# A change to a kernel

A Trainium2 kernel in Tile. Each change is traced through the code before it is run; then its result is given, and at the end why.

## The inputs

From the reference program:

~~~python
D_MODEL = 1024
BATCH = 1
SEQ = 1024
DEPTH = 1
GRID_W = 64
CTX_LEN = 256
D_MIX = D_MODEL
SSD_WIDTH = D_MIX // 2
SSD_HEADDIM = 64
SSD_HEADS = SSD_WIDTH // SSD_HEADDIM
SSD_GROUPS = 2
HEADS_PER_GROUP = SSD_HEADS // SSD_GROUPS
SSD_STATE = 128
SSD_CONV = 3
SSD_CHUNK = 128
XBC_WIDTH = SSD_WIDTH + 2 * SSD_GROUPS * SSD_STATE
FNET_WIDTH = D_MIX // 4
FNET_GROUPS = 4
FNET_GDIM = FNET_WIDTH // FNET_GROUPS
POOL_WINDOWS = (2, 4, 8, 16)
POOL_WIDTH = D_MIX // 4
POOL_GDIM = POOL_WIDTH // len(POOL_WINDOWS)
D_FF = 256 * ((8 * D_MODEL // 3 + 255) // 256)
FFN_CONV = 3
OFF_Z = 0
OFF_XBC = OFF_Z + SSD_WIDTH
OFF_DT = OFF_XBC + XBC_WIDTH
OFF_FNET = OFF_DT + 2 * SSD_HEADS
OFF_POOL = OFF_FNET + FNET_WIDTH
N_IN = OFF_POOL + POOL_WIDTH
ALPHA = (2.0 * DEPTH) ** 0.25
BETA = (8.0 * DEPTH) ** -0.25
EPS = 1e-6
kernel_name = "hybrid_ssd_fourier_pool_convffn_prefix"
~~~

The reference program's inputs, by name, type and shape:

~~~text
x: float32 [1, 1024, 1024]
c: float32 [1, 1024]
ctx: float32 [1, 256, 1024]
c_ctx: float32 [1024]
w_ada: float32 [1, 1024, 6144]
b_ada: float32 [1, 6144]
w_in: float32 [1, 1024, 2064]
ssd_conv_w: float32 [1, 3, 1024]
ssd_conv_b: float32 [1, 1024]
ssd_dt_bias: float32 [1, 2, 8]
ssd_a_log: float32 [1, 2, 8]
ssd_d: float32 [1, 8]
ssd_norm_w: float32 [1, 512]
fnet_w: float32 [1, 4, 64, 64]
pool_w: float32 [1, 4, 64, 64]
pool_scale: float32 [1, 256]
w_out: float32 [1, 1024, 1024]
ln1_g: float32 [1, 1024]
ln1_b: float32 [1, 1024]
ffn_w_up: float32 [1, 1024, 5632]
ffn_conv_w: float32 [1, 3, 3, 5632]
ffn_conv_b: float32 [1, 5632]
ffn_w_down: float32 [1, 2816, 1024]
ln2_g: float32 [1, 1024]
ln2_b: float32 [1, 1024]
~~~

## The kernel

This version passes the check below. Parts that the changes do not touch are left out, as marked.

~~~python
import math
from contextlib import ExitStack
import concourse.bass as bass
import concourse.tile as tile
from concourse import mybir
from concourse._compat import with_exitstack
F32 = mybir.dt.float32
F32R = mybir.dt.float32r
AF = mybir.ActivationFunctionType
ALU = mybir.AluOpType
PSUM = bass.MemoryType.PSUM
P = 128
D = 1024
T = 1024
NT = T // P
KD = D // P
NCTX = 256
DFF = 2816
NPAIR = DFF // P
ALPHA = 2.0 ** 0.25
EPS = 1e-6
def rev_ap(t, hi, n):
    a = t[:, hi : hi + 1]
    return bass.AP(a.tensor, a.offset, [list(a.ap[0]), [-1, n]])
@with_exitstack
# ... lines 26 to 30 left out
):
    nc = tc.nc
    V, S, G, TE = nc.vector, nc.scalar, nc.gpsimd, nc.tensor
    dbg = dbg or {}
    def dump(name, ap):
        if name in dbg:
            nc.sync.dma_start(dbg[name], ap)
    x, ctx_in = x[0], ctx_in[0]
    w_ada, b_ada, w_in, w_out = w_ada[0], b_ada, w_in[0], w_out[0]
    w_up, w_down = ffn_w_up[0], ffn_w_down[0]
    cp = ctx.enter_context(tc.tile_pool(name="cp", bufs=1))
    hp = ctx.enter_context(tc.tile_pool(name="hp", bufs=1))
    ps = ctx.enter_context(tc.tile_pool(name="ps", bufs=1, space=PSUM))
    sm = ctx.enter_context(tc.tile_pool(name="sm", bufs=2))
    qp = ctx.enter_context(tc.tile_pool(name="qp", bufs=1))
    slx = ExitStack()
    sl = slx.enter_context(tc.tile_pool(name="sl", bufs=1))
    def psa(name):
        return ps.tile([P, 1024], F32, tag="A", name=name, bufs=3)
    def psb(name):
        return ps.tile([P, 512], F32, tag="B", name=name, bufs=2)
    def qt(tag, name, shape=(P, 1024), dt=F32):
        return qp.tile(list(shape), dt, tag=tag, name=name)
    rings = {"raw": ("wr0", "wr1"), "W": ("W0", "W1"), "EM": ("EM0", "EM1"), "wp": ("w0", "w1")}
    turn = {}
    def ring(key, name, shape=(P, 1024), dt=F32):
        i = turn[key] = turn.get(key, -1) + 1
        return qt(rings[key][i % len(rings[key])], name, shape, dt)
    def half(tag, name, shape=(P, 512), dt=F32):
        return sl.tile(list(shape), dt, tag=tag, name=name, bufs=2)
    mat = cp.tile([P, 4, P], F32, name="mat")
    nc.sync.dma_start(mat, k_mat)
    ident, tri_f, tri_b, ones = mat[:, 0, :], mat[:, 1, :], mat[:, 2, :], mat[:, 3, :]
    prow = qt("q15", "prow", [P, P])
    V.memset(prow, 0.0)
    r0 = 0
    for src in (c, c_ctx, ssd_conv_w, ssd_conv_b, ssd_norm_w, pool_scale, b_ada[:, 0:2048]):
        v = src
        while len(v.shape) > 1 and v.shape[0] == 1:
            v = v[0]
        v = v.rearrange("t (r q) -> (t r) q", q=P) if len(v.shape) == 2 else v.rearrange("(r q) -> r q", q=P)
        n = v.shape[0]
        nc.sync.dma_start(prow[r0 : r0 + n, :], v)
        r0 += n
    tp = psb("prow_t")
    TE.transpose(tp[:, :P], prow, ident)
    col = cp.tile([P, 70], F32, name="col")
    V.tensor_copy(col, tp[:, :70])
    V.tensor_scalar(col[:, 62:70], col[:, 62:70], 1.0, None, op0=ALU.add)
    sil = cp.tile([P, KD, 32], F32, tag="sil", name="sil")
# ... lines 81 to 83 left out
    def cw(tap, tl):
        return col[:, 16 + tap * 8 + tl : 17 + tap * 8 + tl]
    def cb(tl):
        return col[:, 40 + tl : 41 + tl]
    def htile(tag, name):
        return hp.tile([P, KD, 512], F32R, tag=tag, name=name)
    def newton(r, v, n, name):
        t = sm.tile([P, n], F32, tag=f"rt{n}", name=f"{name}_t")
        V.tensor_tensor(t, r, r, op=ALU.mult)
        V.tensor_tensor(t, t, v, op=ALU.mult)
        V.tensor_scalar(t, t, -0.5, 1.5, op0=ALU.mult, op1=ALU.add)
        q = sm.tile([P, n], F32, tag=f"rq{n}", name=f"{name}_q")
        V.tensor_tensor(q, r, t, op=ALU.mult)
        return q
    def rstd(var, n, name, scale=1.0):
        v = sm.tile([P, n], F32, tag=f"rv{n}", name=f"{name}_v")
        V.tensor_scalar(v, var, scale, EPS, op0=ALU.mult, op1=ALU.add)
        s = sm.tile([P, n], F32, tag=f"rs{n}", name=f"{name}_s")
        S.activation(s, v, AF.Sqrt)
        r = sm.tile([P, n], F32, tag=f"rr{n}", name=f"{name}_r")
        V.reciprocal(r, s)
        return newton(r, v, n, name)
    def ln_stats(srcs, name):
        n = len(srcs)
        mv = sm.tile([P, n, 2], F32, tag=f"bmv{n}", name=f"{name}_mv")
        for i, src in enumerate(srcs):
            st = sm.tile([P, 2, 6], F32, tag="bst", name=f"{name}_st{i}")
            for j in range(2):
                V.bn_stats(st[:, j, :], src[:, j * 512 : (j + 1) * 512])
            V.bn_aggr(mv[:, i, :], st)
        r = rstd(mv[:, :, 1], n, name)
        nmr = sm.tile([P, n], F32, tag=f"nmr{n}", name=f"{name}_nmr")
        V.scalar_tensor_tensor(nmr, mv[:, :, 0], -1.0, r, op0=ALU.mult, op1=ALU.mult)
        return mv[:, :, 0], r, nmr
    def mod_transpose(xns, c0, name):
        n = len(xns)
        w, kk = n * P, 8 // n
        pt = psa(name)
        for k in range(kk):
            for i, xn in enumerate(xns):
                TE.transpose(pt[:, k * w + i * P : k * w + i * P + P], xn[:, (c0 + k) * P : (c0 + k + 1) * P], ident)
        return pt
    def mod_split(pt, n, c0, sc, sh, hi, lo, tmps, lo_eng):
        w, kk = n * P, 8 // n
        per = 512 // w
        for h in range(2):
            k0 = c0 + h * per
            tmp = tmps()
            a = hi(k0, k0 + per)
            for k in range(per):
                src = pt[:, (h * per + k) * w : (h * per + k + 1) * w]
                S.activation(a[:, k, :], src, AF.Identity, bias=sh(k0 + k), scale=sc(k0 + k))
                V.tensor_scalar(tmp[:, k * w : k * w + w], src, sc(k0 + k), sh(k0 + k), op0=ALU.mult, op1=ALU.add)
            lo_eng().tensor_tensor(lo(k0, k0 + per), tmp[:, 0:512].rearrange("p (k n) -> p k n", n=w), a.bitcast(F32),
                                   op=ALU.subtract)
    def cycle(*items):
        st = [-1]
        def nxt():
            st[0] += 1
            return items[st[0] % len(items)]
        return nxt
    def split(raw, hi, lo, eng=None):
        S.activation(hi, raw, AF.Identity)
        (eng or G).tensor_tensor(lo, raw, hi.bitcast(F32), op=ALU.subtract)
    ZW = 264
    def wraw(name):
        return ring("raw", name, [P, 4, ZW])
    wtags = cycle(("wh0", "wl0"), ("wh1", "wl1"))
    def wblock(c0, name, tags=None):
        raw = wraw(f"{name}_r")
        rv = raw[:].rearrange("p a b -> p (a b)")[:, 0:1024].rearrange("p (k n) -> p k n", n=P)
        nc.sync.dma_start(rv, w_in[:, c0 : c0 + P].rearrange("(k p) n -> p k n", p=P))
        th, tl = tags or wtags()
        wh, wl = qt(th, f"{name}_h", [P, KD, P], F32R), qt(tl, f"{name}_l", [P, KD, P], F32R)
        split(rv, wh[:], wl[:])
        return wh, wl
    def zload(j, q):
        raw = wraw(f"zb{j}{q}_r")
        rows = w_in[q * 512 : (q + 1) * 512, :].rearrange("(k p) n -> p k n", p=P)
        if j == 0:
            nc.sync.dma_start(raw[:, :, 0:16], rows[:, :, 1536:1552])
            nc.sync.dma_start(raw[:, :, 16:ZW], rows[:, :, 0:248])
        else:
            nc.sync.dma_start(raw, rows[:, :, 248:512])
        return raw
    def zsplit(j, q, raw, tags):
        wh, wl = qt(tags[0], f"zb{j}{q}_h", [P, 4, ZW], F32R), qt(tags[1], f"zb{j}{q}_l", [P, 4, ZW], F32R)
        split(raw[:], wh[:], wl[:])
        return wh, wl
    xr = {}
    def load_x(t):
        xr[t] = qt(f"q{t}", f"xr{t}")
        nc.sync.dma_start(xr[t], x[t * P : (t + 1) * P, :])
    wa = {}
    watag = cycle(*(f"q{i}" for i in range(8, 14)))
    def load_wa(hf, kk):
        wa[hf, kk] = qt(watag(), f"wa{hf}{kk}", [P, 2, 512])
        src = w_ada[kk * P : (kk + 1) * P, 0:2048].rearrange("p (s n) -> p s n", s=2)
        nc.sync.dma_start(wa[hf, kk], src[:, :, hf * 512 : hf * 512 + 512])
    zb = {}
    for t in range(4):
        load_x(t)
    zr = [zload(0, q) for q in range(2)]
    for kk in range(KD):
        load_wa(0, kk)
    for q in range(2):
        zb[0, q] = zsplit(0, q, zr[q], wtags())
    for kk in range(KD):
        load_wa(1, kk)
    for t in range(4, 8):
        load_x(t)
    zr = [zload(1, q) for q in range(2)]
    for q in range(2):
        zb[1, q] = zsplit(1, q, zr[q], (f"X{2 * q}", f"X{2 * q + 1}"))
    ctxr = [qt(f"q{14 + a}", f"ctxr{a}") for a in range(2)]
    for a in range(2):
        nc.sync.dma_start(ctxr[a], ctx_in[a * P : (a + 1) * P, :])
    hh = [htile("H0", "hh0"), htile("H1", "hh1")]
    hl = [htile("H2", "hl0"), htile("H3", "hl1")]
    ada1 = sl.tile([P, 2, 8, 2], F32, name="ada1")
    def ada_half(hf):
        pm = psb(f"pm{hf}")
        for kk in range(KD):
            for s in range(2):
                TE.matmul(pm[32 * s : 32 * s + 32, :], sil[:, kk, :], wa[hf, kk][:, s, :], start=kk == 0,
                          stop=kk == KD - 1)
        arow = half("xw", f"arow{hf}")
        V.tensor_copy(arow[0:64, :], pm[0:64, :])
        pcol = psb(f"pcol{hf}")
        for q in range(4):
            TE.transpose(pcol[:, q * 64 : q * 64 + 64], arow[0:64, q * P : q * P + P], ident[0:64, 0:64])
        f = slice(hf * 4, hf * 4 + 4)
        pcv = pcol[:, 0:256].rearrange("p (q s j) -> p s q j", s=2, j=32)
        bias = col[:, 54:70].rearrange("p (s f) -> p s f", s=2)[:, :, f]
        V.tensor_tensor(ada1[:, :, f, :], pcv[:, :, :, 0:2], bias.unsqueeze(3).broadcast_to([P, 2, 4, 2]), op=ALU.add)
    tmps = cycle(lambda: half("xw", "ht"), lambda: half("bc", "ht"))
    def latents(gi, c0s):
        for c0 in c0s:
            pt = mod_transpose([xr[4 * gi + i] for i in range(4)], c0, f"h{gi}_{c0}")
            mod_split(pt, 4, c0, lambda k: ada1[:, 1, k, 0:1], lambda k: ada1[:, 0, k, 0:1],
                      lambda a, b: hh[gi][:, a:b, :], lambda a, b: hl[gi][:, a:b, :], lambda: tmps()(),
                      cycle(G, V, G))
    def norm(dst, src, mu, r, nmr, i, eng):
        if eng is S:
            S.activation(dst, src, AF.Identity, bias=nmr[:, i : i + 1], scale=r[:, i : i + 1])
        else:
            eng.tensor_scalar(dst, src, mu[:, i : i + 1], r[:, i : i + 1], op0=ALU.subtract, op1=ALU.mult)
    st = ln_stats([xr[t] for t in range(4)], "ln1_0")
    for i in range(4):
        norm(xr[i], xr[i], *st, i, V)
    def d3(name):
        return sl.tile([P, 10, 16], F32, name=name)
    dtr = sl.tile([P, 10, 16], F32, tag="dtr", name="dtr")
    zs = nc.dram_tensor("z_scratch", [T, 512], F32, kind="Internal").ap()
    def dt_perm(ap):
        return ap.rearrange("p (d g h) -> p d g h", d=2, g=2)
    def dt_out(tl):
        return dtr[:, tl, :].rearrange("p (g d h) -> p d g h", d=2, g=2)
    def zmm(pt, j, t, k, first, last):
        wh, wl = zb[j, k // 4]
        ah = hh[t // 4][:, k, (t % 4) * P : (t % 4 + 1) * P]
        al = hl[t // 4][:, k, (t % 4) * P : (t % 4 + 1) * P]
        for i, (a, b) in enumerate(((ah, wh), (ah, wl), (al, wh))):
            TE.matmul(pt[:, j * 512 : j * 512 + ZW], a, b[:, k % 4, :], start=first and i == 0, stop=last and i == 2)
    def z_out(t, pt):
        V.tensor_copy(dt_out(t), dt_perm(pt[:, 0:16]))
        zst = ring("EM", f"zst{t}", [P, 512])
        S.activation(zst[:, 0:248], pt[:, 16:ZW], AF.Silu)
        S.activation(zst[:, 248:512], pt[:, 512 : 512 + ZW], AF.Silu)
        nc.sync.dma_start(zs[t * P : (t + 1) * P, :], zst)
    ada_half(0)
    latents(0, (0, 2))
    ada_half(1)
    latents(0, (4, 6))
    st = ln_stats([xr[t] for t in range(4, 8)], "ln1_1")
    for i in range(4):
        norm(xr[4 + i], xr[4 + i], *st, i, S if i % 2 else V)
    for t in range(4):
        pt = psa(f"pz{t}")
        for j in range(2):
            for k in range(KD):
                zmm(pt, j, t, k, k == 0, k == KD - 1)
        z_out(t, pt)
    latents(1, (0, 2, 4, 6))
    hch = [qt(f"q{8 + i}", f"hch{i}", [P, 4, NCTX], F32R) for i in range(2)]
    hcl = [qt(f"q{10 + i}", f"hcl{i}", [P, 4, NCTX], F32R) for i in range(2)]
    st = ln_stats([ctxr[0], ctxr[1]], "ln1_2")
    for i in range(2):
        norm(ctxr[i], ctxr[i], *st, i, S if i % 2 else V)
    adar = nc.dram_tensor("ada_scratch", [32, P], F32, kind="Internal").ap()
    aacc = {}
    ptags = [("W0", "W1", "q1", "q2", "q3")[i % 5] for i in range(10)]
    ptags += [("W0", "W1", "X0", "X1", "X2", "X3")[i % 6] for i in range(22)]
    def ada_piece(i):
        j, kk, q = i // 16, (i % 16) // 2, i % 2
        o = 2048 + j * 2048 + q * 1024
        if i % 16 < 2:
# ... lines 281 to 283 left out
        t = qt(ptags[i], f"wad{i}")
        nc.sync.dma_start(t, w_ada[kk * P : (kk + 1) * P, o : o + 1024])
        av = aacc[j, q][:]
        if i % 2:
            S.activation(t, t, AF.Identity, scale=sil[:, kk, 0:1])
            G.tensor_tensor(av, av, t, op=ALU.add)
        else:
            V.scalar_tensor_tensor(av, t, sil[:, kk, 0:1], av, op0=ALU.mult, op1=ALU.add)
    def ada_rows(j):
        pt = psb(f"pada{j}")
        arw = half("xw", f"arw{j}")
        for b in range(4):
            TE.matmul(pt[32 * b : 32 * b + 32, :], ones[:, 0:32], aacc[j, b // 2][:, (b % 2) * 512 : (b % 2) * 512 + 512],
                      start=True, stop=True)
        S.copy(arw, pt)
        for b in range(4):
            nc.sync.dma_start(adar[j * 16 + b * 4 : j * 16 + b * 4 + 4, :].rearrange("(o a) b -> o (a b)", o=1),
                              arw[32 * b : 32 * b + 1, :])
    npiece = [0]
    def pieces(n):
        for _ in range(n):
            if npiece[0] < 32:
                ada_piece(npiece[0])
                npiece[0] += 1
    for t in range(4, 8):
        pt = psa(f"pz{t}")
        for j in range(2):
            for k in range(KD):
                zmm(pt, j, t, k, k == 0, k == KD - 1)
        z_out(t, pt)
        pieces(2)
    wnext = wblock(512 + 4 * P, "wx4", ("q12", "q13"))
    for c0 in (0, 4):
        pt = mod_transpose(ctxr, c0, f"hc_{c0}")
        mod_split(pt, 2, c0, lambda k: ada1[:, 1, k, 1:2], lambda k: ada1[:, 0, k, 1:2],
                  lambda a, b: hch[a // 4][:, a % 4 : a % 4 + b - a, :], lambda a, b: hcl[a // 4][:, a % 4 : a % 4 + b - a, :],
                  lambda: tmps()(), cycle(G, V))
    def proj_feat(w, pt, mids=()):
        mids = list(mids)
        wh, wl = w
        for k in range(KD):
            for i, (a, b) in enumerate(((wh, hh), (wh, hl), (wl, hh))):
                for q in range(2):
                    TE.matmul(pt[:, q * 512 : q * 512 + 512], a[:, k, :], b[q][:, k, :],
                              start=k == 0 and i == 0, stop=k == KD - 1 and i == 2)
            if k % 2 == 1 and mids:
                for f in mids.pop(0):
                    f()
    def proj_ctx(whk, wlk, pt):
        i = 0
        for k in range(KD):
            ch_, cl_ = hch[k // 4][:, k % 4, :], hcl[k // 4][:, k % 4, :]
            for a, b in ((whk(k), ch_), (whk(k), cl_), (wlk(k), ch_)):
                TE.matmul(pt[:, 0:NCTX], a, b, start=i == 0, stop=i == 23)
                i += 1
    def dt_ctx():
        pt = psb("pdtc")
        proj_ctx(lambda k: zb[0, k // 4][0][:, k % 4, 0:P], lambda k: zb[0, k // 4][1][:, k % 4, 0:P], pt)
        dct = half("xw", "dct", [P, NCTX])
        V.tensor_copy(dct[0:16, :], pt[0:16, 0:NCTX])
        return dct
    par = sl.tile([P, 40], F32, name="par")
    nc.sync.dma_start(par[:, 0:16], ssd_dt_bias[0].rearrange("d h -> (d h)").partition_broadcast(P))
    nc.sync.dma_start(par[:, 16:32], ssd_a_log[0].rearrange("d h -> (d h)").partition_broadcast(P))
    nc.sync.dma_start(par[:, 32:40], ssd_d[0].partition_broadcast(P))
    dcol = par[:, 32:40]
    pe = sl.tile([P, 2, 17], F32, name="pe")
    nc.sync.dma_start(pe, k_pool)
    parp = sl.tile([P, 32], F32, name="parp")
# ... lines 353 to 355 left out
    def b10(ap):
        return ap.unsqueeze(1).broadcast_to([P, 10, 16])
    dtv, etot, ecs, ncs = (d3(n) for n in ("dtv", "etot", "ecs", "ncs"))
    nea = sl.tile([P, 16], F32, name="nea")
    wdec = sl.tile([P, 10, 16], F32, name="wdec")
    scr = nc.dram_tensor("cs_scratch", [P, P], F32, kind="Internal").ap()
    dts = {}
    def dsel(ap, d):
        return ap.rearrange("p (t d h) -> p t d h", d=2, h=4)[:, :, d, :]
    def dv(t, tl, d):
        return t[:, tl, :].rearrange("p (g d h) -> p g d h", g=2, d=2)[:, :, d, :]
    def decay_a(dct):
        for j in range(2):
            pt = psb(f"pdct{j}")
            TE.transpose(pt[:, 0:16], dct[0:16, j * P : (j + 1) * P], ident[0:16, 0:16])
            V.tensor_copy(dt_out(8 + j), dt_perm(pt[:, 0:16]))
        dtmp = qt("q15", "dtmp", [P, 6, 10, 16])
        dt1, dt2, dt3, dA, cs, tot = (dtmp[:, i] for i in range(6))
        V.tensor_tensor(dtr, dtr, b10(parp[:, 0:16]), op=ALU.add)
        V.tensor_scalar(dt1, dtr, -1.0, None, op0=ALU.mult)
        V.tensor_tensor(dt1, dt1, dtr, op=ALU.min)
        S.activation(dt1, dt1, AF.Exp)
        S.activation(nea, parp[:, 16:32], AF.Exp)
        V.tensor_scalar(dt2, dt1, 2.0, None, op0=ALU.add)
        V.reciprocal(dt3, dt2)
        V.tensor_tensor(dt1, dt1, dt3, op=ALU.mult)
        V.tensor_tensor(dt2, dt1, dt1, op=ALU.mult)
# ... lines 383 to 385 left out
        V.scalar_tensor_tensor(dt3, dt3, 1.0, dt1, op0=ALU.add, op1=ALU.mult)
        V.tensor_scalar(dtr, dtr, 0.0, None, op0=ALU.max)
        V.scalar_tensor_tensor(dtv, dt3, 2.0, dtr, op0=ALU.mult, op1=ALU.add)
# ... lines 389 to 391 left out
    def decay_b():
        dAf = dts["dA"].rearrange("p t n -> p (t n)")
        cs, tot = dts["cs"], dts["tot"]
        pt = psb("pcs")
        TE.matmul(pt[:, 0:160], tri_f, dAf, start=True, stop=True)
        TE.matmul(pt[:, 160:320], tri_b, dAf, start=True, stop=True)
# ... lines 398 to 405 left out
        V.tensor_tensor(wdec, tot, cs, op=ALU.subtract)
        S.activation(wdec, wdec, AF.Exp)
        V.tensor_tensor(wdec, wdec, dtv, op=ALU.mult)
        V.tensor_tensor(dv(wdec, 8, 0), dv(wdec, 8, 0), dv(etot, 9, 0), op=ALU.mult)
        V.tensor_tensor(dv(wdec, 9, 1), dv(wdec, 9, 1), dv(etot, 8, 1), op=ALU.mult)
    def decay_c():
        csf = dts["cs"].rearrange("p t n -> p (t n)")
        pt = psb("pcsT")
        TE.transpose(pt[:, 0:P], csf[:, 0:128], ident)
        csT = half("xw", "csT", [P, P])
        V.tensor_copy(csT, pt[:, 0:P])
        nc.sync.dma_start(scr, csT)
    blocks = [("B", 4), ("C", 6), ("B", 5), ("C", 7), ("x", 0), ("x", 1), ("x", 2), ("x", 3)]
    bT, cT, btok, xtok = [None] * 2, [None] * 2, [None] * 2, [None] * 4
    btc = sl.tile([P, 2, 256], F32, name="btc")
    xtc = [None]
    def xch(ch):
        return xtok[ch // 2][:, ch % 2, :]
    def conv1d(pt, n, tl, acc):
        S.activation(acc[:, 0:n], pt[:, 0:n], AF.Identity, bias=cb(tl), scale=cw(1, tl))
        V.scalar_tensor_tensor(acc[:, 1:n], pt[:, 0 : n - 1], cw(0, tl), acc[:, 1:n], op0=ALU.mult, op1=ALU.add)
        V.scalar_tensor_tensor(acc[:, 0 : n - 1], pt[:, 1:n], cw(2, tl), acc[:, 0 : n - 1], op0=ALU.mult, op1=ALU.add)
        S.activation(acc[:, 0:n], acc[:, 0:n], AF.Silu)
    def block_a(bi, w, mids):
        kind, tl = blocks[bi]
        pt = psa(f"px{tl}")
        proj_feat(w, pt, mids)
        if kind == "B":
            dst = bT[tl - 4] = qt(f"q{tl - 4}", f"bT{tl}")
        elif kind == "C":
            dst = cT[tl - 6] = qt(f"q{tl - 4}", f"cT{tl}")
        else:
            dst = qt(f"q{6 + tl % 2}", f"cv{tl}")
        acc = None
# ... lines 440 to 469 left out
    ms = nc.dram_tensor("m_scratch", [NT, P, 1024], F32, kind="Internal").ap()
    def chunk_pre(ch, g):
# ... lines 472 to 475 left out
        E, U = eu[:, 0], eu[:, 1]
        gt = sl.tile([P, 2, P], F32, tag="gt", name=f"gt{ch}{g}")
# ... lines 478 to 493 left out
        G.tensor_tensor(U, U, E, op=ALU.mult)
# ... lines 495 to 497 left out
    def pre(n):
        return [lambda a=pres.pop(0): chunk_pre(*a) for _ in range(min(n, len(pres)))]
    dct = [None]
    def dtc():
        dct[0] = dt_ctx()
# ... lines 503 to 516 left out
    ss = nc.dram_tensor("s_scratch", [NT, P, 2, 512], F32, kind="Internal").ap()
    def xweight(eng, src, tl, d, name):
        xw = half("xw", name, [P, 2, 256])
        eng.tensor_tensor(xw[:].rearrange("p g (h q) -> p g h q", q=64),
                          src.rearrange("p (g h q) -> p g h q", g=2, q=64),
                          dv(wdec, tl, d).unsqueeze(3).broadcast_to([P, 2, 4, 64]), op=ALU.mult)
        return xw
    stag = [cycle("q6", "q7"), cycle("q12", "q13")]
    state = [None, None]
    def init_state(d):
        pt = psb(f"pinit{d}")
        xw = [xweight(V if j else G, xtc[0][:, j, :], 8 + j, d, f"xwc{d}{j}") for j in range(2)]
        for g in range(2):
            for j in range(2):
                TE.matmul(pt[:, g * 256 : g * 256 + 256], btc[:, j, g * P : g * P + P], xw[j][:, g, :],
                          start=j == 0, stop=j == 1)
        state[d] = qt(stag[d](), f"st{d}_0", [P, 2, 256])
        S.copy(state[d], pt[:].rearrange("p (g n) -> p g n", g=2))
        nc.sync.dma_start(ss[7 * d][:, d, :], state[d][:].rearrange("p g n -> p (g n)"))
# ... lines 536 to 538 left out
        pt = psb(f"pst{d}_{ch}")
        for g in range(2):
            TE.matmul(pt[:, g * 256 : g * 256 + 256], btok[g][:, ch, :], xw[:, g, :], start=True, stop=True)
        dst, src = qt(stag[d](), f"st{d}_{n + 1}", [P, 2, 256]), state[d]
# ... lines 543 to 548 left out
    def steps(n):
        return [lambda: state_step(n, 0), lambda: state_step(n, 1)]
    PQW = [None]
    def four_weights():
        pq = qt("q15", "PQW", [P, 768])
        G.memset(pq, 0.0)
        PQ = pq[:, 0:512].rearrange("p (j q n) -> p j q n", j=2, q=2)
# ... lines 556 to 560 left out
        pt = psb("pPQ")
# ... lines 562 to 565 left out
        for j in range(2):
            for g in range(2):
                r = slice(g * 64, g * 64 + 64)
                V.tensor_copy(PQ[r, j, :, r], pt[r, j * 128 : j * 128 + 128].rearrange("p (q d) -> p q d", q=2))
        for gi in range(4):
            r = slice((gi % 2) * 64, (gi % 2) * 64 + 64)
            nc.sync.dma_start(pw[r, gi // 2, r], pool_w[0, gi])
        PQW[0] = (PQ, pw)
    def four_fold(j, f, tag):
# ... lines 575 to 583 left out
        ex = sm.tile([P, 4], F32, tag="fex", name=f"fex{j}")
# ... lines 585 to 589 left out
    def four_chan(j, feo, ex):
        PQ = PQW[0][0]
        ftt = qt("q6", f"ft{j}")
        ft = ftt[:].rearrange("p (n q d) -> p n q d", q=2, d=P)
        for h in range(2):
            pt = psb(f"pft{j}{h}")
            for n in range(2):
                for q in range(2):
# ... lines 598 to 600 left out
            S.copy(ftt[:, h * 512 : h * 512 + 512], pt)
        pt = psb(f"pex{j}")
        TE.matmul(pt[:, 0:2], PQ[:, j, 0, :], ex[:, 0:2], start=True, stop=True)
        yx = sm.tile([P, 3], F32, tag="fyx", name=f"fyx{j}")
# ... lines 605 to 607 left out
    def four_dft(j, y):
        ft, yx = fts[j]
        py = psa(f"py{j}")
        for nt in range(4):
            tab = ring("W", f"dft{j}{nt}", [P, 2, 512])
            nc.sync.dma_start(tab, k_dft[:, nt])
            for q in range(2):
# ... lines 615 to 617 left out
        def strided(ap, first, step, n):
            a = ap[:, first : first + 1]
            return bass.AP(a.tensor, a.offset, [list(a.ap[0]), [step, n]])
        for par_ in range(2):
            sc = yx[:, 0:1] if par_ == 0 else yx[:, 2:3]
            V.scalar_tensor_tensor(strided(y, par_, 2, 256), strided(py, par_, 2, 256), sc, strided(yo, par_, 2, 256),
                                   op0=ALU.add, op1=ALU.add)
            n = 255 if par_ == 0 else 256
            k1 = 510 if par_ == 0 else 511
            V.scalar_tensor_tensor(strided(y, 1024 - k1, 2, n), strided(py, k1, -2, n), sc, strided(yo, k1, -2, n),
                                   op0=ALU.add, op1=ALU.subtract)
        V.tensor_copy(y[:, 512:513], yx[:, 1:2])
    W = T + 32
    def proj_p(j, w, mids):
        pt = psa(f"pp{j}")
        proj_feat(w, pt, mids)
        t = qt(f"q{8 + j}", f"pT{j}", [P, W])
        G.memset(t[:, 0:16], 0.0)
        G.memset(t[:, T + 16 : W], 0.0)
        S.copy(t[:, 16 : T + 16], pt)
        return t
    def pool_sums(j, p):
        def wt(name):
            return ring("W", f"{name}_{j}", [P, W])
        s2, s4 = wt("s2"), wt("s4")
        V.tensor_tensor(s2[:, 1:W], p[:, 1:W], p[:, 0 : W - 1], op=ALU.add)
        up = slice(64, P)
        if j == 0:
            V.tensor_tensor(s4[up, 2 : W - 1], s2[up, 3:W], s2[up, 1 : W - 2], op=ALU.add)
            sums = (s2, s4)
        else:
            V.tensor_tensor(s4[:, 2 : W - 1], s2[:, 3:W], s2[:, 1 : W - 2], op=ALU.add)
            s8 = wt("s8")
# ... lines 651 to 662 left out
    def pool_mix(j, p):
        pw = PQW[0][1]
        pt = psa(f"ppool{j}")
        for q in range(2):
            TE.matmul(pt[:, q * 512 : q * 512 + 512], pw[:, j, :], p[:, 16 + q * 512 : 528 + q * 512], start=True,
                      stop=True)
        S.activation(p[:, 0:T], pt, AF.Identity, scale=col[:, 52 + j : 53 + j])
    zzt = cycle(*(["bc"]))
    yT = [None] * 4
    ytag = {2: "q0", 3: "q12", 1: "q13", 0: "q7"}
    lastc = [None]
    loads = {}
    def chunk_load(ch):
        M = ring("EM", f"M{ch}", [P, 8, P])
        nc.sync.dma_start(M[:].rearrange("p a b -> p (a b)"), ms[ch])
        st = ring("S", f"S{ch}", [P, 2, 512])
        nc.sync.dma_start(st, ss[ch])
        zz = half("bc", f"z{ch}")
        nc.sync.dma_start(zz, zs[ch * P : (ch + 1) * P, :])
        loads[ch] = M, st, zz
    rings["S"] = ("q10", "q11")
    rings["t1"] = ("q4", "q5")
    def chunk_y(ch):
        l = slice(ch * P, ch * P + P)
        xt = xch(ch)
        M, st, zz = loads[ch]
        y = half("xw", f"y{ch}")
        G.tensor_tensor(y[:].rearrange("p (h q) -> p h q", q=64), xt.rearrange("p (h q) -> p h q", q=64),
                        dcol.unsqueeze(2).broadcast_to([P, 8, 64]), op=ALU.mult)
        po = psa(f"po{ch}")
        for g in range(2):
            for d in range(2):
                TE.matmul(po[:, (g * 2 + d) * 256 : (g * 2 + d) * 256 + 256], cT[g][:, l],
                          st[:, d, g * 256 : g * 256 + 256], start=True, stop=True)
        pd = psb(f"pd{ch}")
        for i in range(8):
            TE.matmul(pd[:, i * 64 : i * 64 + 64], M[:, i, :], xt[:, i * 64 : i * 64 + 64], start=True, stop=True)
        t1 = ring("t1", f"t1_{ch}", [P, 2, 2, 256])
        V.tensor_tensor(t1[:].rearrange("p g d (h q) -> p (g d h) q", q=64), po[:].rearrange("p (a q) -> p a q", q=64),
                        ecs[:, ch, :].unsqueeze(2).broadcast_to([P, 16, 64]), op=ALU.mult)
        yv = y[:].rearrange("p (g n) -> p g n", g=2)
        V.tensor_tensor(y, y, pd, op=ALU.add)
        for d in range(2):
            G.tensor_tensor(yv, yv, t1[:, :, d, :], op=ALU.add)
        V.tensor_tensor(y, y, zz, op=ALU.mult)
        ssq = sm.tile([P, 2], F32, tag="ss", name=f"ss{ch}")
        for g in range(2):
            S.activation(zz[:, g * 256 : g * 256 + 256], y[:, g * 256 : g * 256 + 256], AF.Square,
                         accum_out=ssq[:, g : g + 1])
        v = sm.tile([P, 2], F32, tag="sv", name=f"sv{ch}")
        V.tensor_scalar(v, ssq, 1.0 / 256.0, EPS, op0=ALU.mult, op1=ALU.add)
        r = sm.tile([P, 2], F32, tag="sr", name=f"sr{ch}")
        S.activation(r, v, AF.Ln)
        S.activation(r, r, AF.Exp, scale=-0.5)
        r = newton(r, v, 2, f"ssn{ch}")
        V.tensor_tensor(yv, yv, r.unsqueeze(2).broadcast_to([P, 2, 256]), op=ALU.mult)
        return ch, y
    def chunk_out(ch, y):
        py = psb(f"pyt{ch}")
        for k in range(4):
            TE.transpose(py[:, k * P : k * P + P], y[:, k * P : k * P + P], ident)
        if yT[ch // 2] is None:
            yT[ch // 2] = qt(ytag[ch // 2], f"yT{ch // 2}", [P, 4, 256])
        V.tensor_tensor(yT[ch // 2][:, :, (ch % 2) * P : (ch % 2) * P + P], py[:].rearrange("p (k n) -> p k n", n=P),
                        col[:, 48:52].unsqueeze(2).broadcast_to([P, 4, P]), op=ALU.mult)
    def Y(i):
        def f():
            if i < NT:
                cur = chunk_y(order[i])
            if i > 0:
                chunk_out(*lastc[0])
            if i < NT:
                lastc[0] = cur
            if i + 2 < NT:
                chunk_load(order[i + 2])
        return f
# ... lines 739 to 741 left out
    w, wnext = wnext, wblock(1552 + P, "wf1")
    pf = psa("pf0")
    proj_feat(w, pf, [rest[0:1], [lambda: block_b(*prev)], [lambda: init_state(0)], [lambda: init_state(1)] + rest[1:2]])
    f0 = four_fold(0, pf, "q14")
    w, wnext = wnext, wblock(1808, "wp0")
    pf = psa("pf1")
    proj_feat(w, pf, [steps(0) + rest[2:3], steps(1), steps(2) + rest[3:], steps(3)])
    chunk_load(order[0])
# ... lines 750 to 754 left out
    pool_sums(0, p0)
    p1 = proj_p(1, wnext, [[Y(1)], [lambda: four_dft(0, f0[0])], [Y(2)], []])
    four_chan(1, *f1)
    Y(3)()
    pool_sums(1, p1)
    four_dft(1, f1[0])
    Y(4)()
    pool_mix(0, p0)
    Y(5)()
    Y(6)()
    pool_mix(1, p1)
    Y(7)()
    Y(8)()
    wotag = [("wh0", "wl0"), ("wh1", "wl1"), ("X2", "X3"), ("q6", "q15"), ("q4", "q5"), ("X0", "X1"), ("q10", "q11"),
             ("q2", "q3")]
    KO = (4, 0, 1, 2, 3, 6, 5, 7)
    rings["wraw"] = ("wr0", "wr1", "W0", "W1")
    wo = {}
    for i, k in enumerate(KO):
        raw = ring("wraw", f"wor{k}")
        nc.sync.dma_start(raw, w_out[k * P : (k + 1) * P, :])
        wo[k] = qt(wotag[i][0], f"woh{k}", dt=F32R), qt(wotag[i][1], f"wol{k}", dt=F32R)
        split(raw[:], wo[k][0][:], wo[k][1][:], V if i % 2 else G)
    yh, yl = [None, None], [None, None]
    leng = cycle(G, V)
    for q in (1, 0):
        yh[q], yl[q] = htile(f"H{q}", f"yh{q}"), htile(f"H{2 + q}", f"yl{q}")
        for pr in (2 * q, 2 * q + 1):
            s = slice((pr % 2) * 256, (pr % 2) * 256 + 256)
            split(yT[pr][:], yh[q][:, 0:4, s], yl[q][:, 0:4, s], leng())
        for i, yy in enumerate((f0[0], f1[0], p0, p1)):
            split(yy[:, q * 512 : q * 512 + 512], yh[q][:, 4 + i, :], yl[q][:, 4 + i, :], leng())
    for j in range(2):
        dump(f"yh{j}", yh[j][:].bitcast(F32)); dump(f"yl{j}", yl[j][:].bitcast(F32))
    slx.close()
    post = ctx.enter_context(tc.tile_pool(name="post", bufs=1, reuse_waits="tile"))
    g1b = qt("EM0", "g1b")
    nc.sync.dma_start(g1b, adar[0:8, :].rearrange("a b -> (a b)").partition_broadcast(P))
    lng = qt("EM1", "ln1g")
    nc.sync.dma_start(lng, ln1_g[0].partition_broadcast(P))
    lnb = post.tile([P, D], F32, tag="p1", name="ln1b")
    nc.sync.dma_start(lnb, ln1_b[0].partition_broadcast(P))
    a2r = post.tile([16, P], F32, tag="p2", name="a2r")
    nc.sync.dma_start(a2r, adar[8:24, :])
    xatag = ("q7", "q13", "q9", "q8", "q1", "q14", "q12", "q0")
    xa = [None] * NT
    xnc = cycle(lambda n: qt("W0", n), lambda n: qt("W1", n), lambda n: post.tile([P, D], F32, tag="p0", name=n))
    def out_mm(pt, t, k, first, last):
        q = t // 4
        a = yh[q][:, k, (t % 4) * P : (t % 4 + 1) * P]
        b = yl[q][:, k, (t % 4) * P : (t % 4 + 1) * P]
        for i, (u, v) in enumerate(((a, wo[k][0]), (a, wo[k][1]), (b, wo[k][0]))):
            for nb in range(2):
                TE.matmul(pt[:, nb * 512 : nb * 512 + 512], u, v[:, nb * 512 : nb * 512 + 512],
                          start=first and i == 0, stop=last and i == 2)
    def out_tiles(ts):
        for t in ts:
            xa[t] = qt(xatag[t], f"xa{t}")
            nc.sync.dma_start(xa[t], x[t * P : (t + 1) * P, :])
        pts = [psa(f"pout{t}") for t in ts]
        for i, k in enumerate(KO):
            for t, pt in zip(ts, pts):
                out_mm(pt, t, k, i == 0, i == KD - 1)
        for t, pt in zip(ts, pts):
            z = xnc()(f"z{t}")
            V.tensor_tensor(z, pt, g1b, op=ALU.mult)
            V.scalar_tensor_tensor(xa[t], xa[t], ALPHA, z, op0=ALU.mult, op1=ALU.add)
    def post1(ts):
        st = ln_stats([xa[t] for t in ts], f"pn1_{ts[0]}")
        for i, t in enumerate(ts):
            norm(xa[t], xa[t], *st, i, S)
            G.tensor_tensor(xa[t], xa[t], lng, op=ALU.mult)
            (G if i == 0 else V).tensor_tensor(xa[t], xa[t], lnb, op=ALU.add)
        st = ln_stats([xa[t] for t in ts], f"ln2_{ts[0]}")
        xns = []
        for i, t in enumerate(ts):
            xn = xnc()(f"xn{t}")
            norm(xn, xa[t], *st, i, S)
            xns.append(xn)
        return xns
    h2h, h2l = [None, None], [None, None]
    rings["ht2"] = ("wr0", "wr1")
    def post2(ts, xns):
        q = ts[0] // 4
        if h2h[q] is None:
            h2h[q], h2l[q] = htile(f"H{q}", f"h2h{q}"), htile(f"H{2 + q}", f"h2l{q}")
        o = (min(ts) % 4) * P
        xs = [xn for _, xn in sorted(zip(ts, xns), key=lambda a: a[0])]
        for c0 in (0, 4):
            pt = mod_transpose(xs, c0, f"h2_{ts[0]}_{c0}")
            mod_split(pt, 2, c0, lambda k: ada2[:, 8 + k : 9 + k], lambda k: ada2[:, k : k + 1],
                      lambda a, b: h2h[q][:, a:b, o : o + 2 * P], lambda a, b: h2l[q][:, a:b, o : o + 2 * P],
                      lambda: ring("ht2", "h2t"), lambda: G)
    out_tiles((7, 6, 5))
    n76 = post1((7, 6))
    pt = psb("pa2")
    TE.transpose(pt[:, 0:16], a2r, ident[0:16, 0:16])
    ada2 = cp.tile([P, 16], F32, name="ada2")
    V.tensor_copy(ada2[:, 0:8], pt[:, 0:8])
    V.tensor_scalar(ada2[:, 8:16], pt[:, 8:16], 1.0, None, op0=ALU.add)
    out_tiles((4,))
    n54 = post1((5, 4))
    out_tiles((3,))
    post2((7, 6), n76)
    out_tiles((2,))
    n32 = post1((3, 2))
    post2((5, 4), n54)
    out_tiles((1, 0))
    n10 = post1((1, 0))
    post2((3, 2), n32)
    NCT = 2 * NPAIR
    chan = [(n // 2) + (n % 2) * NPAIR for n in range(NCT)]
    utags = cycle(("wh0", "wl0"), ("wh1", "wl1"))
    def up_weights(n):
        ct = chan[n]
        raw = ring("ht2", f"wur{ct}", [P, KD, P])
        nc.sync.dma_start(raw, w_up[:, ct * P : (ct + 1) * P].rearrange("(k p) n -> p k n", p=P))
        th, tl = utags()
        wh, wl = qt(th, f"wuh{ct}", [P, KD, P], F32R), qt(tl, f"wul{ct}", [P, KD, P], F32R)
        split(raw[:], wh[:], wl[:])
        return wh, wl
    cvtag = cycle("p0", "p1", "p2")
    def cvt(name, shape=(P, T)):
        return post.tile(list(shape), F32, tag=cvtag(), name=name)
    ffc = cp.tile([P, 440], F32, tag="sil", name="ffc")
    ffr = post.tile([110, 4, P], F32, tag="p2", name="ffr")
# ... lines 881 to 885 left out
    g2b = post.tile([P, D], F32, tag="p3", name="g2b")
    nc.sync.dma_start(g2b, adar[24:32, :].rearrange("a b -> (a b)").partition_broadcast(P))
    taps = [(dy, dx) for dy in (-1, 0, 1) for dx in (-1, 0, 1) if (dy, dx) != (0, 0)]
    units = []
    seen = set()
    def down_unit(u):
        group, t, nb = u
        pt = psb(f"pdn{group[0][0]}_{t}_{nb}")
        n = 3 * len(group)
        i = 0
        s = slice(nb * 512, nb * 512 + 512)
        for _, gh, gl, wh, wl in group:
# ... lines 898 to 901 left out
        if (t, nb) in seen:
            V.tensor_tensor(xa[t][:, s], xa[t][:, s], pt, op=ALU.add)
        else:
            V.scalar_tensor_tensor(xa[t][:, s], xa[t][:, s], ALPHA, pt, op0=ALU.mult, op1=ALU.add)
            seen.add((t, nb))
    def conv2d(pt, ct, parts=1):
# ... lines 908 to 911 left out
        for h in range(parts):
# ... lines 913 to 915 left out
            for dy, dx in taps:
                w = (dy + 1) * 3 + dx + 1
                r0, r1 = max(a, -dy), min(b, 16 - max(0, dy))
                c0, c1 = max(0, -dx), 64 - max(0, dx)
                dst = av[:, r0:r1, c0:c1]
                V.scalar_tensor_tensor(dst, pv[:, r0 + dy : r1 + dy, c0 + dx : c1 + dx],
                                       ffc[:, w * 44 + ct : w * 44 + ct + 1], dst, op0=ALU.mult, op1=ALU.add)
        return acc
    gtags = [("X0", "X1", "X2", "X3"), ("q2", "q3", "q4", "q5"), ("q6", "q10", "q11", "q15"), ("EM0", "EM1", "W0", "W1")]
    def up_half(pt, w, q):
        for k in range(KD):
            for j, (a, b) in enumerate(((w[0], h2h), (w[0], h2l), (w[1], h2h))):
                TE.matmul(pt[:, q * 512 : q * 512 + 512], a[:, k, :], b[q][:, k, :],
                          start=k == 0 and j == 0, stop=k == KD - 1 and j == 2)
    wu = {0: up_weights(0), 1: up_weights(1)}
    first = [psa("pu_0"), psa("pu_1")]
    for n in range(2):
        up_half(first[n], wu[n], 1)
    pt = psb("pffc")
    for j in range(4):
        TE.transpose(pt[:, j * 110 : j * 110 + 110], ffr[:, j, :], ident[0:110, 0:110])
    V.tensor_copy(ffc, pt[:, 0:440])
    post2((1, 0), n10)
    for q in range(2):
        dump(f"h2h{q}", h2h[q][:].bitcast(F32)); dump(f"h2l{q}", h2l[q][:].bitcast(F32))
    HOLD = NCT - 4
    group, queue, acc_v = [], [], None
    for n in range(NCT):
# ... lines 944 to 947 left out
        if n < 2:
            pt = first[n]
            up_half(pt, w, 0)
        else:
            pt = psa(f"pu{ct}")
            for k in range(KD):
                for j, (a, b) in enumerate(((w[0], h2h), (w[0], h2l), (w[1], h2h))):
                    for q in range(2):
                        TE.matmul(pt[:, q * 512 : q * 512 + 512], a[:, k, :], b[q][:, k, :],
                                  start=k == 0 and j == 0, stop=k == KD - 1 and j == 2)
                if k % 2 == 1 and units and n < HOLD + 0:
                    down_unit(units.pop(0))
        parts = 2 if n == NCT - 1 else 1
        acc = conv2d(pt, ct, parts)
        units.extend(queue)
# ... lines 963 to 968 left out
        for h in range(parts):
# ... lines 970 to 972 left out
            split(acc[:, s], gh[:, s], gl[:, s])
        raw = ring("ht2", f"wdr{i}")
        nc.sync.dma_start(raw, w_down[i * P : (i + 1) * P, :])
        G.tensor_tensor(raw, raw, g2b, op=ALU.mult)
# ... lines 977 to 987 left out
    for u in queue:
        down_unit(u)
        _, t, nb = u
# ... lines 991 to 995 left out
        else:
            sc = cvt(f"lnsc{t}")
            acc2 = sm.tile([P, 2], F32, tag="lnacc", name=f"lnacc{t}")
            S.activation(sc, z, AF.Identity, accum_out=acc2[:, 0:1])
            nmu = sm.tile([P, 1], F32, tag="nmu", name=f"nmu{t}")
# ... lines 1001 to 1003 left out
            nmr = sm.tile([P, 1], F32, tag="nmr1", name=f"nmr{t}")
            V.tensor_tensor(nmr, nmu, r, op=ALU.mult)
        S.activation(z, z, AF.Identity, bias=nmr, scale=r)
        G.tensor_tensor(z, z, lng, op=ALU.mult)
# ... lines 1008 to 1038 left out
_INS = ["x", "c", "ctx", "c_ctx", "w_ada", "b_ada", "w_in", "ssd_conv_w", "ssd_conv_b", "ssd_dt_bias", "ssd_a_log",
        "ssd_d", "ssd_norm_w", "fnet_w", "pool_w", "pool_scale", "w_out", "ln1_g", "ln1_b", "ffn_w_up", "ffn_conv_w",
        "ffn_conv_b", "ffn_w_down", "ln2_g", "ln2_b"]
_CONSTS = ["k_mat", "k_dft", "k_c64", "k_pool"]
_OUTS = [((1, T, D), "float32")]
def kernel(**inputs):
# ... lines 1045 to 1052 left out
    for name in _INS + _CONSTS:
        a = _np.ascontiguousarray(cst[name] if name in cst else inputs[name])
        arrays[f"in_{name}_dram"] = a
        args.append(nc.dram_tensor(f"in_{name}_dram", a.shape, _mybir.dt.from_np(a.dtype), kind="ExternalInput").ap())
    for i, (shape, dtype) in enumerate(_OUTS):
        dt = _mybir.dt.from_np(_np.dtype(dtype))
        args.append(nc.dram_tensor(f"out_{i}_dram", shape, dt, kind="ExternalOutput").ap())
# ... lines 1060 to 1065 left out
~~~

## The check

Each version is built for the chip and then run in the instruction-level simulator with its race detector on. The run must end, and the outputs must be finite and agree with the reference within bounds. A version can fail by a data race, a semaphore race, a deadlock, NaN or inf, wrong values, a read of memory that it has not written, or a refusal by the build. The simulator fills memory that was never written with NaN and refuses most reads of bytes that still belong to an earlier tile. Tile gives a tile its slot at its first write; tiles of one tag take their slots in the order in which the code first writes them, while other ready work may be reordered; a deadlock over slots is found when the kernel is built.

## Change 1, to the kernel above

~~~diff
--- before.py
+++ after.py
@@ -46,9 +46,9 @@
     slx = ExitStack()
     sl = slx.enter_context(tc.tile_pool(name="sl", bufs=1))
     def psa(name):
-        return ps.tile([P, 1024], F32, tag="A", name=name, bufs=3)
+        return ps.tile([P, 1024], F32, tag="A", name=name, bufs=2)
     def psb(name):
-        return ps.tile([P, 512], F32, tag="B", name=name, bufs=2)
+        return ps.tile([P, 512], F32, tag="B", name=name, bufs=4)
     def qt(tag, name, shape=(P, 1024), dt=F32):
         return qp.tile(list(shape), dt, tag=tag, name=name)
     rings = {"raw": ("wr0", "wr1"), "W": ("W0", "W1"), "EM": ("EM0", "EM1"), "wp": ("w0", "w1")}
@@ -115,26 +115,21 @@
         nmr = sm.tile([P, n], F32, tag=f"nmr{n}", name=f"{name}_nmr")
         V.scalar_tensor_tensor(nmr, mv[:, :, 0], -1.0, r, op0=ALU.mult, op1=ALU.mult)
         return mv[:, :, 0], r, nmr
-    def mod_transpose(xns, c0, name):
+    def modulate(xns, c0, c1, sc, sh, hi, lo, tmps, lo_eng, name):
         n = len(xns)
-        w, kk = n * P, 8 // n
-        pt = psa(name)
-        for k in range(kk):
-            for i, xn in enumerate(xns):
-                TE.transpose(pt[:, k * w + i * P : k * w + i * P + P], xn[:, (c0 + k) * P : (c0 + k + 1) * P], ident)
-        return pt
-    def mod_split(pt, n, c0, sc, sh, hi, lo, tmps, lo_eng):
-        w, kk = n * P, 8 // n
-        per = 512 // w
-        for h in range(2):
-            k0 = c0 + h * per
+        w, kk = n * P, 4 // n
+        for k0 in range(c0, c1, kk):
+            pt = psb(f"{name}_{k0}")
+            for k in range(kk):
+                for i, xn in enumerate(xns):
+                    TE.transpose(pt[:, k * w + i * P : k * w + i * P + P], xn[:, (k0 + k) * P : (k0 + k + 1) * P], ident)
             tmp = tmps()
-            a = hi(k0, k0 + per)
-            for k in range(per):
-                src = pt[:, (h * per + k) * w : (h * per + k + 1) * w]
+            a = hi(k0, k0 + kk)
+            for k in range(kk):
+                src = pt[:, k * w : (k + 1) * w]
                 S.activation(a[:, k, :], src, AF.Identity, bias=sh(k0 + k), scale=sc(k0 + k))
                 V.tensor_scalar(tmp[:, k * w : k * w + w], src, sc(k0 + k), sh(k0 + k), op0=ALU.mult, op1=ALU.add)
-            lo_eng().tensor_tensor(lo(k0, k0 + per), tmp[:, 0:512].rearrange("p (k n) -> p k n", n=w), a.bitcast(F32),
+            lo_eng().tensor_tensor(lo(k0, k0 + kk), tmp[:, 0:512].rearrange("p (k n) -> p k n", n=w), a.bitcast(F32),
                                    op=ALU.subtract)
     def cycle(*items):
         st = [-1]
@@ -217,12 +212,9 @@
         bias = col[:, 54:70].rearrange("p (s f) -> p s f", s=2)[:, :, f]
         V.tensor_tensor(ada1[:, :, f, :], pcv[:, :, :, 0:2], bias.unsqueeze(3).broadcast_to([P, 2, 4, 2]), op=ALU.add)
     tmps = cycle(lambda: half("xw", "ht"), lambda: half("bc", "ht"))
-    def latents(gi, c0s):
-        for c0 in c0s:
-            pt = mod_transpose([xr[4 * gi + i] for i in range(4)], c0, f"h{gi}_{c0}")
-            mod_split(pt, 4, c0, lambda k: ada1[:, 1, k, 0:1], lambda k: ada1[:, 0, k, 0:1],
-                      lambda a, b: hh[gi][:, a:b, :], lambda a, b: hl[gi][:, a:b, :], lambda: tmps()(),
-                      cycle(G, V, G))
+    def latents(gi, c0, c1):
+        modulate([xr[4 * gi + i] for i in range(4)], c0, c1, lambda k: ada1[:, 1, k, 0:1], lambda k: ada1[:, 0, k, 0:1],
+                 lambda a, b: hh[gi][:, a:b, :], lambda a, b: hl[gi][:, a:b, :], lambda: tmps()(), cycle(G, V, G), f"h{gi}")
     def norm(dst, src, mu, r, nmr, i, eng):
         if eng is S:
             S.activation(dst, src, AF.Identity, bias=nmr[:, i : i + 1], scale=r[:, i : i + 1])
@@ -252,9 +244,9 @@
         S.activation(zst[:, 248:512], pt[:, 512 : 512 + ZW], AF.Silu)
         nc.sync.dma_start(zs[t * P : (t + 1) * P, :], zst)
     ada_half(0)
-    latents(0, (0, 2))
+    latents(0, 0, 4)
     ada_half(1)
-    latents(0, (4, 6))
+    latents(0, 4, 8)
     st = ln_stats([xr[t] for t in range(4, 8)], "ln1_1")
     for i in range(4):
         norm(xr[4 + i], xr[4 + i], *st, i, S if i % 2 else V)
@@ -264,7 +256,7 @@
             for k in range(KD):
                 zmm(pt, j, t, k, k == 0, k == KD - 1)
         z_out(t, pt)
-    latents(1, (0, 2, 4, 6))
+    latents(1, 0, 8)
     hch = [qt(f"q{8 + i}", f"hch{i}", [P, 4, NCTX], F32R) for i in range(2)]
     hcl = [qt(f"q{10 + i}", f"hcl{i}", [P, 4, NCTX], F32R) for i in range(2)]
     st = ln_stats([ctxr[0], ctxr[1]], "ln1_2")
@@ -313,11 +305,9 @@
         z_out(t, pt)
         pieces(2)
     wnext = wblock(512 + 4 * P, "wx4", ("q12", "q13"))
-    for c0 in (0, 4):
-        pt = mod_transpose(ctxr, c0, f"hc_{c0}")
-        mod_split(pt, 2, c0, lambda k: ada1[:, 1, k, 1:2], lambda k: ada1[:, 0, k, 1:2],
-                  lambda a, b: hch[a // 4][:, a % 4 : a % 4 + b - a, :], lambda a, b: hcl[a // 4][:, a % 4 : a % 4 + b - a, :],
-                  lambda: tmps()(), cycle(G, V))
+    modulate(ctxr, 0, 8, lambda k: ada1[:, 1, k, 1:2], lambda k: ada1[:, 0, k, 1:2],
+             lambda a, b: hch[a // 4][:, a % 4 : a % 4 + b - a, :], lambda a, b: hcl[a // 4][:, a % 4 : a % 4 + b - a, :],
+             lambda: tmps()(), cycle(G, V), "hc")
     def proj_feat(w, pt, mids=()):
         mids = list(mids)
         wh, wl = w
@@ -681,7 +671,7 @@
         nc.sync.dma_start(zz, zs[ch * P : (ch + 1) * P, :])
         loads[ch] = M, st, zz
     rings["S"] = ("q10", "q11")
-    rings["t1"] = ("q4", "q5")
+    rings["t1"] = ("q4",)
     def chunk_y(ch):
         l = slice(ch * P, ch * P + P)
         xt = xch(ch)
@@ -765,14 +755,17 @@
     pool_mix(1, p1)
     Y(7)()
     Y(8)()
-    wotag = [("wh0", "wl0"), ("wh1", "wl1"), ("X2", "X3"), ("q6", "q15"), ("q4", "q5"), ("X0", "X1"), ("q10", "q11"),
+    wotag = [("wh0", "wl0"), ("wh1", "wl1"), ("X2", "X3"), ("q6", "q15"), ("X0", "X1"), ("q4", "EM0"), ("q10", "q11"),
              ("q2", "q3")]
     KO = (4, 0, 1, 2, 3, 6, 5, 7)
     rings["wraw"] = ("wr0", "wr1", "W0", "W1")
     wo = {}
+    g1b = qt("q5", "g1b")
+    nc.sync.dma_start(g1b, adar[0:8, :].rearrange("a b -> (a b)").partition_broadcast(P))
     for i, k in enumerate(KO):
         raw = ring("wraw", f"wor{k}")
         nc.sync.dma_start(raw, w_out[k * P : (k + 1) * P, :])
+        (G if i % 2 else V).tensor_tensor(raw, raw, g1b, op=ALU.mult)
         wo[k] = qt(wotag[i][0], f"woh{k}", dt=F32R), qt(wotag[i][1], f"wol{k}", dt=F32R)
         split(raw[:], wo[k][0][:], wo[k][1][:], V if i % 2 else G)
     yh, yl = [None, None], [None, None]
@@ -788,8 +781,6 @@
         dump(f"yh{j}", yh[j][:].bitcast(F32)); dump(f"yl{j}", yl[j][:].bitcast(F32))
     slx.close()
     post = ctx.enter_context(tc.tile_pool(name="post", bufs=1, reuse_waits="tile"))
-    g1b = qt("EM0", "g1b")
-    nc.sync.dma_start(g1b, adar[0:8, :].rearrange("a b -> (a b)").partition_broadcast(P))
     lng = qt("EM1", "ln1g")
     nc.sync.dma_start(lng, ln1_g[0].partition_broadcast(P))
     lnb = post.tile([P, D], F32, tag="p1", name="ln1b")
@@ -816,9 +807,7 @@
             for t, pt in zip(ts, pts):
                 out_mm(pt, t, k, i == 0, i == KD - 1)
         for t, pt in zip(ts, pts):
-            z = xnc()(f"z{t}")
-            V.tensor_tensor(z, pt, g1b, op=ALU.mult)
-            V.scalar_tensor_tensor(xa[t], xa[t], ALPHA, z, op0=ALU.mult, op1=ALU.add)
+            V.scalar_tensor_tensor(xa[t], xa[t], ALPHA, pt, op0=ALU.mult, op1=ALU.add)
     def post1(ts):
         st = ln_stats([xa[t] for t in ts], f"pn1_{ts[0]}")
         for i, t in enumerate(ts):
@@ -840,19 +829,17 @@
             h2h[q], h2l[q] = htile(f"H{q}", f"h2h{q}"), htile(f"H{2 + q}", f"h2l{q}")
         o = (min(ts) % 4) * P
         xs = [xn for _, xn in sorted(zip(ts, xns), key=lambda a: a[0])]
-        for c0 in (0, 4):
-            pt = mod_transpose(xs, c0, f"h2_{ts[0]}_{c0}")
-            mod_split(pt, 2, c0, lambda k: ada2[:, 8 + k : 9 + k], lambda k: ada2[:, k : k + 1],
-                      lambda a, b: h2h[q][:, a:b, o : o + 2 * P], lambda a, b: h2l[q][:, a:b, o : o + 2 * P],
-                      lambda: ring("ht2", "h2t"), lambda: G)
-    out_tiles((7, 6, 5))
+        modulate(xs, 0, 8, lambda k: ada2[:, 8 + k : 9 + k], lambda k: ada2[:, k : k + 1],
+                 lambda a, b: h2h[q][:, a:b, o : o + 2 * P], lambda a, b: h2l[q][:, a:b, o : o + 2 * P],
+                 lambda: ring("ht2", "h2t"), lambda: G, f"h2_{ts[0]}")
+    out_tiles((7, 6))
     n76 = post1((7, 6))
     pt = psb("pa2")
     TE.transpose(pt[:, 0:16], a2r, ident[0:16, 0:16])
     ada2 = cp.tile([P, 16], F32, name="ada2")
     V.tensor_copy(ada2[:, 0:8], pt[:, 0:8])
     V.tensor_scalar(ada2[:, 8:16], pt[:, 8:16], 1.0, None, op0=ALU.add)
-    out_tiles((4,))
+    out_tiles((5, 4))
     n54 = post1((5, 4))
     out_tiles((3,))
     post2((7, 6), n76)
~~~

### Trace

1. The hunks in order.
   - `psa` goes from `bufs=3` to `bufs=2`. `psb` goes from 2 to 4.
   - `mod_transpose` and `mod_split` become `modulate`, which uses one `psb` tile per 512 columns.
   - `latents` and its three calls, the context block and `post2` move to `modulate`.
   - `rings["t1"]` keeps only `q4`.
   - `wotag` entries 4 and 5 become `("X0","X1")` and `("q4","EM0")`.
   - `g1b` moves from `EM0` to `q5`, is loaded before the `wo` loop, and multiplies `raw` there.
   - `out_tiles` drops the `z` tile and reads `pt` directly.
   - The groups `(7,6,5)`, `(4,)` become `(7,6)`, `(5,4)`.

2. PSUM space. `[P,1024]` F32 is 4096 bytes per partition, two banks; `[P,512]` is one bank. Before: 3·2 + 2·1 = 8. After: 2·2 + 4·1 = 8. The Trainium skill gives 8 banks per partition, so the sum fits exactly.

3. `modulate` with n=4: w=512, kk=1. `latents(0,0,4)` runs k0=0,1,2,3, and each writes `pt[:, 0:512]` by four transposes at columns 0, 128, 256, 384.
   - The input slice is `xn[:, k0*128 : k0*128+128]`. `hi(k0,k0+1)` gives `[P,1,512]`, `src = pt[:,0:512]`, and `tmp` is viewed as `[P,1,512]`.
   - `latents(0,4,8)` runs 4..7 and `latents(1,0,8)` runs 0..7, so all eight k are covered for both groups.

4. `modulate` with n=2: w=256, kk=2, so k0=0,2,4,6. Transposes land at 0, 128, 256, 384.
   - For the context, k0=6 gives `hch[1][:, 2:4, :]`, and k0=2 gives `hch[0][:, 2:4, :]`. No call crosses the `a // 4` border.
   - For `post2`, `h2h[q][:, k0:k0+2, o:o+256]` matches `tmp` viewed as `[P,2,256]`.
   - `tmps()` and `lo_eng()` are still called once per 512 columns. The engine for `lo` has only SBUF operands, so a GpSimd turn is legal.

5. Does any transpose into a shared bank disturb another? Each writes its own 128 fp32 columns and nothing accumulates; the Trainium skill says several transposes packed into one bank are fine for that reason. Closed.

6. Does any place need three `A` tiles at once?
   - `out_tiles` now asks for two at most: (7,6), (5,4), 3, 2, (1,0).
   - `first = [psa("pu_0"), psa("pu_1")]` holds both slots until `conv2d` at n=0 and n=1, which needs `up_half(pt, w, 0)`, which needs `h2h[0]` complete from `post2((1, 0), n10)`. That call formerly took a `psa` tile; now it takes `psb(f"{name}_{k0}")`. So the two held slots do not block it.
   - `pffc` is a `psb` tile as well. At n=2, `psa(f"pu{ct}")` takes the slot of n=0 after its convolution.

7. `psa` inside `proj_feat` mids. `proj_p(1, ...)` holds `pp1` while `Y(1)`, `four_dft(0)` and `Y(2)` run.
   - The `po` tile of `Y(1)` takes the second slot and is released by the `t1` multiply. `py0` takes it next, then the `po` tile of `Y(2)`. `pp1` keeps its own slot throughout.
   - Each visible mid needs one `A` tile at a time. `pd` and `pyt` are `psb`.
   - `block_a` holds `px`, and the previous `px` is read by `conv1d`.
   - The bodies of `block_b`, `chunk_pre`, `four_fold` and the first pooled projection call are partly left out, so their slots cannot be counted here.

8. The B tag around `ada_half`: the order is pm0, pcol0, h0_0..h0_3, pm1, pcol1, h0_4..h0_7. Does pm1 wait for something that needs pm1? h0_0..3 need normalised `xr` and `ada1` features 0..3, written by `ada_half(0)`. `ada1[:, 1, k, 0:1]` with k≤3 needs nothing from half 1. No cycle.

9. The `xnc` cycle now serves only `xn`: xn7=W0, xn6=W1, xn5=p0, xn4=W0, xn3=W1, xn2=p0, xn1=W0, xn0=W1.
   - xn4 is written in `post1((5,4))`, but xn7 is read last in `post2((7,6), n76)`, which is later in the code. Is this a slot deadlock?
   - The release of xn7 needs the transposes into `h2_7_*`, their evacuation into `h2h[1]` (tag H1) and `h2l[1]` (H3), and `ht2` slots.
   - H1 and H3 are free once tiles 7, 6, 5, 4 have been multiplied; both groups come earlier. `ada2` comes from `pa2`, also earlier. None of these reads xn4 or its statistics, so the wait is one-way and other ready work can pass it.
   - xn2=p0 waits for xn5, released by `post2((5,4))`; that needs xn4, whose slot follows from `post2((7,6))`. xn0=W1 waits for xn3, released by `post2((3,2))`, which needs xn2. The chain ends.
   - The `sm` tags have two buffers; the held `ln2_5` statistics block later groups only, and `post2` uses no `sm` tile.

10. `g1b` in `q5`. The ring line `rings["t1"] = ("q4",)` leaves q5 without a t1 tile. Its later user is `gtags[1]`, long after the last multiply by `g1b`.
    - `nc.sync.dma_start(g1b, adar[0:8, :]...)` reads rows that `ada_rows(0)` writes. Between the new place and the old one there are only the `wo` loop, the `yh` splits, dumps and `slx.close()`, none of which writes `adar`. The call of `ada_rows` itself is in left-out lines, but it cannot lie in that printed stretch.
    - One t1 slot: t1 of chunk n+1 waits for two GpSimd adds of chunk n, which need nothing from chunk n+1.

11. `wotag`: `("q4","EM0")` is written at i=5, k=6. q4 is freed by the last chunk's adds. EM0 is freed by the last `M` matmul or store. `g1b` no longer takes EM0, and `lng` takes EM1. EM0 is next used by `gtags[3]`, after `out_tiles((1, 0))`. X0 and X1 appear once. All 16 tags are distinct and none is in `xatag`.

12. Arithmetic. `raw` row r, column n becomes w_out[r,n]·g1[n], so the sum over r gives g1[n]·(y·w)[n], what `z` held. The split follows the multiply, so hi and lo both carry the gate. `raw`, `g1b` are F32 SBUF tiles, all 128 partitions, legal on V and G.
    - `V.scalar_tensor_tensor(xa[t], xa[t], ALPHA, pt, ...)` has one PSUM input, which the Trainium skill allows for VectorE.

13. Weighing. The riskiest new access is the gating of `raw` by `g1b`, closed by the `adar` order and the freed q5; next is the two-slot A tag, closed by `post2` going to `psb`. No printed line yields a fault. What remains is a slot demand in unseen lines. The forecast is a pass.

Verdict before the run: it passes the check (chance of passing: 87 in 100).

### Result

The version passed the check.

## Why change 1 passed

A near version deadlocked:

~~~text
DeadlockException: Deadlock detected!
Tile h2_1_0_4191 (needed by I-4192, InstMatmult from kernel.py::124) is waiting for a slot of tag 'A' of pool 'ps' (bufs=2); all of that tag's slots are held by pu_0_4135, pu_1_4136.
If the tiles on a line above must be live at the same time, raise bufs= for their tag or give some of them another tag.
  line 1059, in kernel: with _tile.TileContext(nc) as tc:
~~~

From that version to this one (the hunks that bear on the fault; 6 others are left out):

~~~diff
--- before.py
+++ after.py
@@ -116,24 +116,19 @@
         V.scalar_tensor_tensor(nmr, mv[:, :, 0], -1.0, r, op0=ALU.mult, op1=ALU.mult)
         return mv[:, :, 0], r, nmr
-    def mod_transpose(xns, c0, name):
+    def modulate(xns, c0, c1, sc, sh, hi, lo, tmps, lo_eng, name):
         n = len(xns)
-        w, kk = n * P, 8 // n
-        pt = psa(name)
-        for k in range(kk):
-            for i, xn in enumerate(xns):
-                TE.transpose(pt[:, k * w + i * P : k * w + i * P + P], xn[:, (c0 + k) * P : (c0 + k + 1) * P], ident)
-        return pt
-    def mod_split(pt, n, c0, sc, sh, hi, lo, tmps, lo_eng):
-        w, kk = n * P, 8 // n
-        per = 512 // w
-        for h in range(2):
-            k0 = c0 + h * per
+        w, kk = n * P, 4 // n
+        for k0 in range(c0, c1, kk):
+            pt = psb(f"{name}_{k0}")
+            for k in range(kk):
+                for i, xn in enumerate(xns):
+                    TE.transpose(pt[:, k * w + i * P : k * w + i * P + P], xn[:, (k0 + k) * P : (k0 + k + 1) * P], ident)
             tmp = tmps()
-            a = hi(k0, k0 + per)
-            for k in range(per):
-                src = pt[:, (h * per + k) * w : (h * per + k + 1) * w]
+            a = hi(k0, k0 + kk)
+            for k in range(kk):
+                src = pt[:, k * w : (k + 1) * w]
                 S.activation(a[:, k, :], src, AF.Identity, bias=sh(k0 + k), scale=sc(k0 + k))
                 V.tensor_scalar(tmp[:, k * w : k * w + w], src, sc(k0 + k), sh(k0 + k), op0=ALU.mult, op1=ALU.add)
-            lo_eng().tensor_tensor(lo(k0, k0 + per), tmp[:, 0:512].rearrange("p (k n) -> p k n", n=w), a.bitcast(F32),
+            lo_eng().tensor_tensor(lo(k0, k0 + kk), tmp[:, 0:512].rearrange("p (k n) -> p k n", n=w), a.bitcast(F32),
                                    op=ALU.subtract)
     def cycle(*items):
@@ -840,9 +830,7 @@
         o = (min(ts) % 4) * P
         xs = [xn for _, xn in sorted(zip(ts, xns), key=lambda a: a[0])]
-        for c0 in (0, 4):
-            pt = mod_transpose(xs, c0, f"h2_{ts[0]}_{c0}")
-            mod_split(pt, 2, c0, lambda k: ada2[:, 8 + k : 9 + k], lambda k: ada2[:, k : k + 1],
-                      lambda a, b: h2h[q][:, a:b, o : o + 2 * P], lambda a, b: h2l[q][:, a:b, o : o + 2 * P],
-                      lambda: ring("ht2", "h2t"), lambda: G)
+        modulate(xs, 0, 8, lambda k: ada2[:, 8 + k : 9 + k], lambda k: ada2[:, k : k + 1],
+                 lambda a, b: h2h[q][:, a:b, o : o + 2 * P], lambda a, b: h2l[q][:, a:b, o : o + 2 * P],
+                 lambda: ring("ht2", "h2t"), lambda: G, f"h2_{ts[0]}")
     out_tiles((7, 6))
     n76 = post1((7, 6))
~~~

The easiest place to break was the two-slot tag "A". The two tiles of `first = [psa("pu_0"), psa("pu_1")]` take both slots when `up_half(first[n], wu[n], 1)` first writes them, and that is the only work on them before `post2((1, 0), n10)`. Neither tile can be released until its `conv2d`. That needs `up_half(pt, w, 0)`, which reads `h2h[0]` and `h2l[0]`, completed only by this `post2`.

What keeps it right is `pt = psb(f"{name}_{k0}")` in `modulate`: the transposes of tiles 1 and 0 take slots of tag "B" (`bufs=4`). `pffc`, taken between, is a "B" tile as well and is read out by `V.tensor_copy(ffc, pt[:, 0:440])`.

The near version still had `pt = psa(name)` in `mod_transpose`, called with `f"h2_{ts[0]}_{c0}"`. Its message names that tile, `h2_1_0_4191`, waiting for tag 'A' with `bufs=2`, held by `pu_0_4135` and `pu_1_4136`. The wait is circular: the holders need what the waiting tile produces. The rule, that a new tile needs a free slot of its tag, is stated by the message.

In the starting kernel the same `psa` call stands in `mod_transpose`; `bufs=3` protected it by leaving a third slot.

On a chip. No chip run of this version is shown, and a pass in the simulator leaves that open.

The trace in hindsight. Step 6 decided it: it saw both "A" slots held, the dependence on `h2h[0]`, and the move of `post2` to `psb`. The near version's message names the waiting tile and both holders of that cycle. Recounted: 2·2 + 4·1 = 8 banks, 16 distinct `wotag` tags, and the W0, W1, p0 order of the `xn` tiles all agree with the code. Step 7 left open the slot demand of unseen bodies such as `block_b` and `chunk_pre`, and step 10 the unseen call of `ada_rows`. The pass settles both for this build and simulator run. The slot chain of step 9 is settled in the same way.

To carry over. When a PSUM tag loses a slot, look for a place that holds all its remaining slots at once and check that everything needed to release them draws on another tag.
